# A change to a kernel

A Trainium2 kernel in raw Bass. Each change is traced through the code before it is run; then its result is given, and at the end why.

## The inputs

From the reference program:

~~~python
D_MODEL = 1024
BATCH = 1
SEQ = 256
DEPTH = 1
CHUNK = 64
N_MEM = 256
EPS = 1e-6
SB_HEADS = 8
SB_HEAD_DIM = 64
SB_WIDTH = SB_HEADS * SB_HEAD_DIM
SB_Q_BLOCK = 128
GDN_HEADS = 4
GDN_HEAD_DIM = 128
GDN_WIDTH = GDN_HEADS * GDN_HEAD_DIM
CONV_WIDTH = 4
X_HEADS = 4
X_HEAD_DIM = D_MODEL // X_HEADS
PEER_HEADS = 8
PEER_KEYS = 128
PEER_EXPERTS = PEER_KEYS * PEER_KEYS
PEER_TOPK = 16
PEER_QDIM = 256
PEER_TOKEN_BLOCK = 128
IN_SPLIT_SIZES = (SB_WIDTH, SB_WIDTH, SB_WIDTH, GDN_WIDTH, GDN_WIDTH, GDN_WIDTH, GDN_WIDTH,
                  GDN_HEADS, GDN_HEADS, D_MODEL, D_MODEL)
IN_COLS = 3 * SB_WIDTH + 4 * GDN_WIDTH + 2 * GDN_HEADS + 2 * D_MODEL
GLA_HEADS = 4
GLA_DK = 128
GLA_DV = 128
GLA_LOWRANK = 16
GLA_TAU = 16.0
GLA_QK = GLA_HEADS * GLA_DK
GLA_V = GLA_HEADS * GLA_DV
SGU_GROUPS = 4
SGU_GROUP_DIM = 128
SGU_BLOCK = 128
SGU_W = SGU_GROUPS * SGU_GROUP_DIM
PEER_DKEY = 256
PEER_NKEYS = 128
PEER_EXPERTS_2 = PEER_NKEYS * PEER_NKEYS
def setup_inputs(seed=0):
    out = dict(first_inputs(seed))
    for name, value in second_inputs(seed + 1).items():
        if name != "x":
            out[name + "_2"] = value
    return out
def setup_inputs(seed=0):
    import zlib
    import numpy as np
    out = dict(_drawn_inputs(seed))
    spreads = {}
    factors = {'g_cross': 3.327,
     'g_mem': 2.79,
     'gla_norm_g_2': 67.424,
     'sgu_ln_g_2': 154.462,
     'sgu_ln_b_2': 156.218,
     'sgu_b_2': 74.261,
     'g_peer': 3.065,
     'norm2_g_2': 21.175}
    for name, (base, spread) in spreads.items():
        noise = np.random.default_rng([zlib.crc32(name.encode()), seed]).standard_normal(out[name].shape)
        drawn = base * np.exp(spread * noise) if base else spread * noise
        out[name] = __import__('jax').numpy.asarray(drawn.astype(out[name].dtype))
    for name, factor in factors.items():
        out[name] = (out[name] * factor).astype(out[name].dtype)
    return out
~~~

## The kernel

This version passes the check below. Parts that the changes do not touch are left out, as marked.

~~~python
import itertools
from contextlib import ExitStack
import concourse.bass as bass
from concourse import mybir
ALU = mybir.AluOpType
ACT = mybir.ActivationFunctionType
AX = mybir.AxisListType
F32 = mybir.dt.float32
F32R = mybir.dt.float32r
I32 = mybir.dt.int32
U32 = mybir.dt.uint32
P = 128
S = 256
NT = S // P
D = 1024
KD = D // P
# ... lines 17 to 29 left out
PH, TOPK, NK = 8, 16, 128
LOWRANK = 16
GLA_TAU = 16.0
RAW, SPLIT, PARTS = 4, 2, 2
# ... lines 34 to 36 left out
GAIN_SLOTS = 2
TK_STEPS, TK_PARTS, TK_SHIFTED = 27, 8, 18
RING, VRING = 8, 20
# ... lines 40 to 46 left out
class Signal:
    def __init__(self, sem):
        self.sem, self.base, self.n = sem, 0, 0
    def up(self, by=1):
        self.n += by
        return by
    def at(self, k):
        return self.base + k
class Core:
    def __init__(self, nc, ctx):
        self.nc, self.ctx, self.signals, self.names = nc, ctx, {}, {}
        self.units, self.loaded, self.load_limit, self.query_slot, self.repeated = [], 0, 0, 0, set()
# ... lines 59 to 65 left out
    def sb(self, name, shape, dt=F32, ctx=None, side=None):
        n = self.names[name] = self.names.get(name, 0) + 1
        name = name if n == 1 else f"{name}_{n}"
        return (ctx or self.ctx).enter_context(self.nc.sbuf_tensor(name, shape, dt, side=side))
    def open_layer(self):
        layer = ExitStack()
        self.XNT = tuple(self.sb(n, [P, KD, S], F32R, layer) for n in ("XNT_high", "XNT_low"))
# ... lines 73 to 77 left out
    def load_gains(self, sp):
        while self.gains_loaded < min(len(self.gains), self.gains_used + GAIN_SLOTS):
            k = self.gains_loaded
            sig = self.named(f"gain_in{k % GAIN_SLOTS}")
            sp.dma_start(self.gain[:, k % GAIN_SLOTS, :],
                         self.gains[k].partition_broadcast(P)).then_inc(sig.sem, sig.up(16))
            self.gains_loaded += 1
    def sqrt_table(self):
        sig = self.named("sqrt_table")
        self.nc.scalar.activation(self.unread[:, :], self.ones[:, 0:1], ACT.Sqrt).then_inc(sig.sem, sig.up())
# ... lines 88 to 104 left out
    def loads_of(self, m):
        return sum(1 for i in range(m % RAW, m + 1, RAW) if i not in self.repeated)
    def load_unit(self, sp):
# ... lines 108 to 113 left out
        sig = self.named(f"weights_in{m % RAW}")
        sp.dma_start(self.raw(m).rearrange("p (k n) -> p k n", k=kt), view).then_inc(sig.sem, 16)
        self.loaded += 1
    def reload(self, sp, upto):
        while self.reloads < upto:
            sp.wait_ge(self.named("weights_low").sem, PARTS * (self.reloads + 1))
            self.load_unit(sp)
            self.reloads += 1
    def query_home(self, p, rows):
# ... lines 123 to 129 stand in the diff
        sp.dma_start(self.query_home(p, rows), wq.rearrange("(k p) n -> p k n", p=P)[:, :, p * UNIT_COLS:(p + 1) * UNIT_COLS]
                     ).then_inc(sig.sem, sig.up(16))
    def query_in(self, p):
        return self.named(("first_query_in", "second_query_in", "other_queries_in")[min(p, 2)])
    def part(self, t, m, b):
        n = self.units[m][1] * self.units[m][2] // PARTS
        return t[:, m % SPLIT, b * n:(b + 1) * n]
# ... lines 137 to 139 left out
    def high(self, act, upto):
        while self.high_parts < upto:
            m, b = divmod(self.high_parts, PARTS)
            if b == 0:
                act.wait_ge(self.named(f"weights_in{m % RAW}").sem, 16 * self.loads_of(m))
                if m >= SPLIT:
                    act.wait_ge(self.named("projected").sem, self.used_at[m - SPLIT])
            self.nc.scalar.activation(self.part(self.w_hi, m, b), self.raw_part(m, b),
                                      ACT.Copy).then_inc(self.named("weights_high").sem, 1)
            self.high_parts += 1
    def low(self, v, upto):
        while self.low_parts < upto:
            m, b = divmod(self.low_parts, PARTS)
            v.wait_ge(self.named("weights_high").sem, self.low_parts + 1)
            self.nc.vector.tensor_tensor(self.part(self.w_lo, m, b), self.raw_part(m, b), self.part(self.w_hi, m, b).bitcast(F32),
                                         ALU.subtract).then_inc(self.named("weights_low").sem, 1)
            self.low_parts += 1
# ... lines 157 to 159 left out
class Filler:
    def __init__(self, K, src, units, dsts):
        self.K, self.src, self.units, self.dsts = K, src, units, dsts
        self.out = K.named("filled")
        self.out_base, self.chunk, self.evacuations = self.out.n, 0, 0
        done = K.named("projected")
        for u, m in enumerate(units):
            K.used_at[m] = done.n + u + 1
    def matmuls(self, pe, chunks):
        K = self.K
        ps, mm = K.ps, K.nc.tensor.matmul
        done = K.named("projected")
        for _n in range(min(chunks, CHUNKS * len(self.units) - self.chunk)):
            u, part = divmod(self.chunk, CHUNKS)
            m, (c, quarter) = self.units[u], divmod(part, CHUNKS // 2)
            hi, lo = K.split_weights(m)
            if part == 0 and u >= 2:
                pe.wait_ge(self.out.sem, self.out_base + u - 1)
            if c == 0 and quarter % 2 == 0:
                pe.wait_ge(K.named("weights_low").sem, PARTS * m + quarter // 2 + 1)
            for i in (2 * quarter, 2 * quarter + 1):
                for p, (w, x) in enumerate(((hi, self.src[0]), (hi, self.src[1]), (lo, self.src[0]))):
                    last = mm(ps[:, 6 + u % 2, c * S:(c + 1) * S], w[:, i, c * P:(c + 1) * P], x[:, i, :],
                              start=i == 0 and p == 0, stop=i == KD - 1 and p == 2)
            if part == CHUNKS - 1:
                last.then_inc(done.sem, done.up())
            self.chunk += 1
# ... lines 187 to 192 left out
class SecondTile:
    def __init__(self, K, src, units, dst):
        self.K, self.src, self.units, self.dst = K, src, units, dst
        self.out, self.done = K.named("evacuated_vec"), K.named("projected")
        self.base, self.chunk, self.added = self.done.n, 0, 0
        for u, (m, _col) in enumerate(units):
            K.used_at[m] = self.base + u + 1
    def matmuls(self, pe, chunks):
        K = self.K
        for _n in range(min(chunks, KD * len(self.units) - self.chunk)):
            u, i = divmod(self.chunk, KD)
            m = self.units[u][0]
            hi, lo = K.split_weights(m)
            if i == 0 and u >= 2:
                pe.wait_ge(self.out.sem, self.out.at(u - 1))
            if i % (KD // PARTS) == 0:
                pe.wait_ge(K.named("weights_low").sem, PARTS * m + i // (KD // PARTS) + 1)
            for p, (w, x) in enumerate(((hi, self.src[0]), (hi, self.src[1]), (lo, self.src[0]))):
                last = K.nc.tensor.matmul(K.ps[:, 6 + u % 2, 0:UNIT_COLS], x[:, i, P:2 * P], w[:, i, :],
                                          start=i == 0 and p == 0, stop=i == KD - 1 and p == 2)
            if i == KD - 1:
                last.then_inc(self.done.sem, self.done.up())
            self.chunk += 1
    def add(self, v):
        u = self.added
        c = self.units[u][1]
        v.wait_ge(self.done.sem, self.base + u + 1)
# ... lines 220 to 222 left out
class Setup:
    def __init__(self, K, A):
        self.K, self.A = K, A
# ... lines 226 to 232 left out
    def keep(self, ap, pattern, base, channel, op=ALU.is_ge, fillv=0.0):
        self.K.nc.gpsimd.wait_ge(self.chk.sem, self.chk.n)
        self.K.nc.gpsimd.affine_select(out=ap, in_=ap, compare_op=op, fill=fillv, base=base, pattern=pattern,
                                       channel_multiplier=channel).then_inc(self.chk.sem, self.chk.up())
    def first(self):
        K, A, nc = self.K, self.A, self.K.nc
# ... lines 239 to 255 left out
        K, A = self.K, self.A
# ... lines 257 to 268 left out
        for _n in range(1, RAW):
            K.load_unit(sp)
    def transposes(self, pe):
        K, nc, ps = self.K, self.K.nc, self.K.ps
# ... lines 273 to 278 left out
        K, nc, ps = self.K, self.K.nc, self.K.ps
# ... lines 280 to 283 left out
    def exponent(self, act):
        K, sig = self.K, self.K.named("gate_exp")
        act.wait_ge(self.params_in.sem, 16 * 7)
        K.nc.scalar.activation(K.a_exp[:, :], K.a_log[:, :], ACT.Exp).then_inc(sig.sem, sig.up())
    def constants(self, pool):
        K, chk, fill, keep, g = self.K, self.chk, self.fill, self.keep, self.K.nc.gpsimd
# ... lines 290 to 313 left out
        g.iota(K.iota16i[:, :], [[1, TOPK]], base=0, channel_multiplier=0).then_inc(chk.sem, chk.up())
# ... lines 315 to 326 left out
def cols_jobs(K, units, src, dst, op, engine, arg=None, scale=1.0):
# ... lines 328 to 340 left out
def rows_jobs(K, units, src, dst, op, engine, scale=1.0, tiles=NT):
# ... lines 342 to 347 left out
def stage_project(K, jobs, splits=(), split_waits={}, conv=None, norm_next=False, sigmoid=None, queries=None,
# ... lines 349 to 351 left out
    done, e_act, e_vec, step, wlo, s_hi, s_lo, padded, taps, silu, gate = (K.named(n) for n in (
# ... lines 353 to 364 left out
    def evacuated(eng, upto):
        a = sum(1 for j in jobs[:upto] if j[8] == "A")
        if a:
            eng.wait_ge(e_act.sem, e_act.at(a))
        if upto - a:
            eng.wait_ge(e_vec.sem, e_vec.at(upto - a))
# ... lines 371 to 379 left out
        K.used_at[jobs[j][1]] = done.n + j + 1
    prefetch = last_unit + 1 if queries else min(last_unit + 2, K.load_limit)
    with nc.Block() as block:
        @block.sync
        def _(sp):
# ... lines 385 to 389 left out
            if queries:
                wq, rows, ahead = queries
# ... lines 392 to 407 left out
        def _(pe):
            for j, (kind, n, src, off, m, k, dst, op, e, arg, scale) in enumerate(jobs):
# ... lines 410 to 413 left out
                if kind == "N":
                    T, half = divmod(n_jobs.index(j), 2)
# ... lines 416 to 420 left out
                    last.then_inc(done.sem, done.up())
# ... lines 422 to 444 left out
                last.then_inc(done.sem, done.up())
        @block.scalar
        def _(act):
# ... lines 448 to 459 left out
            for j, (kind, n, src, off, m, k, dst, op, e, arg, scale) in enumerate(jobs):
# ... lines 461 to 470 left out
                if kind == "N":
                    T, half = divmod(n_jobs.index(j), 2)
                    act.wait_ge(done.sem, done.at(j + 1))
# ... lines 474 to 480 left out
                if e == "A":
                    act.wait_ge(done.sem, done.at(j + 1))
# ... lines 483 to 494 left out
        def _(v):
# ... lines 496 to 521 left out
            for j, (kind, n, src, off, m, k, dst, op, e, arg, scale) in enumerate(jobs):
# ... lines 523 to 537 left out
                if kind == "N":
                    i = n_jobs.index(j)
                    T, half = divmod(i, 2)
# ... lines 541 to 547 left out
                if e == "V":
                    v.wait_ge(done.sem, done.at(j + 1))
# ... lines 550 to 569 left out
def stage_stick_breaking(K, qT, kT, v_rows, o_pair, fill):
# ... lines 571 to 574 left out
    A, R = G * S, G * (S + P)
# ... lines 576 to 578 left out
    with ExitStack() as ctx, nc.Block() as block:
# ... lines 580 to 649 left out
        def _(act):
# ... lines 651 to 671 left out
            for g in range(NG):
                act.wait_ge(o_ps.sem, o_ps.at(g + 1))
                ac.activation(o_pair[0][:, 2 * g:2 * g + 2, :], ps[:, 2 * g:2 * g + 2, 0:S], ACT.Copy).then_inc(o_out.sem, o_out.up())
        @block.vector
        def _(v):
# ... lines 677 to 685 left out
            for g in range(NG):
                v.wait_ge(o_out.sem, o_out.at(g + 1))
                ve.tensor_tensor(o_pair[1][:, 2 * g:2 * g + 2, :], ps[:, 2 * g:2 * g + 2, 0:S],
                                 o_pair[0][:, 2 * g:2 * g + 2, :].bitcast(F32), ALU.subtract).then_inc(o_low.sem, o_low.up())
# ... lines 690 to 703 left out
def stage_delta_rule(K, cv, gzT, ba, o_pair, fill, gate, x_rows):
# ... lines 705 to 708 left out
    with ExitStack() as ctx, nc.Block() as block:
        def sb(name, shape, dt=F32):
            return K.sb("gd_" + name, shape, dt, ctx)
        def pairs(t):
            return t[:, :, :, :].rearrange("p t h c -> p (t h) c")
        def half(b):
# ... lines 715 to 717 left out
        kr, vr = sb("kr", [P, NT, GH, P]), sb("vr", [P, NT, GH, P])
# ... lines 719 to 786 left out
        def _(v):
# ... lines 788 to 841 left out
            for n in range(1, len(LEVELS)):
# ... lines 843 to 851 left out
                if n <= NT:
                    T = n - 1
                    ve.tensor_tensor(vb[:, T, :, :], vr[:, T, :, :], bc(beta[:, T, :], P), ALU.mult).then_inc(rhs.sem, rhs.up())
# ... lines 855 to 897 left out
        def _(act):
# ... lines 899 to 907 left out
            for T in range(NT):
                act.wait_ge(rows_ps.sem, rows_ps.at(T + 1))
                ac.activation(vr[:, T, :, :], bank4(4 + T), ACT.Copy).then_inc(rows_out.sem, rows_out.up())
# ... lines 911 to 971 left out
            for T in range(NT):
                tt = slice(T * P, (T + 1) * P)
                act.wait_ge(o_gated.sem, o_gated.at(T + 1))
                ac.activation(o_pair[0][:, :, tt], oT[:, :, tt], ACT.Copy).then_inc(o_high.sem, o_high.up())
# ... lines 976 to 979 left out
        def _(pe):
# ... lines 981 to 1011 left out
            for n, (ready, done) in enumerate(((k_n, gram_k), (q_n, gram_q))):
# ... lines 1013 to 1019 left out
                last.then_inc(done.sem, done.up())
# ... lines 1021 to 1093 left out
            for n in range(NCH):
# ... lines 1095 to 1119 left out
                for h in range(GH):
# ... lines 1121 to 1123 left out
                    last = mm(o, u_[half(b), T, h, :], e_up[half(b), T, h, :], start=n == 0, stop=True)
                last.then_inc(o_ps.sem, o_ps.up())
                if n == 2 or n == NCH - 1:
# ... lines 1127 to 1129 left out
                    pe.wait_ge(o_sq.sem, o_sq.at(t + 1))
                    if t == 0:
                        pe.wait_ge(w_out.sem, w_out.at(2))
# ... lines 1133 to 1139 stand in the diff
    sc = float(XD) ** -0.5
    f = fill.units
    s_ps, mx, nmx, ex, den, w_rdy, wt_ps, wt_out, o_ps, o_out, o_low = (sg(n) for n in (
        "att_scores", "x_max", "x_neg_max", "softmax_exp", "softmax_inverse_sum", "att_weights", "transposed_psum", "transposed_vec",
        "heads_out_psum", "heads_out", "operand_low"))
    with ExitStack() as ctx, nc.Block() as block:
        pr = K.sb("x_p", [P, XH, NT, NM], ctx=ctx)
        pT = K.sb("x_pT", [P, XH, NM // P, S], ctx=ctx)
        m_ = K.sb("x_m", [P, XH, NT], ctx=ctx)
# ... lines 1149 to 1154 stand in the diff
            mm = nc.tensor.matmul
            def scores(h):
                pe.wait_ge(fill.out.sem, fill.out_base + h + 1)
                if h >= 2:
                    pe.wait_ge(ex.sem, ex.at(NT * (h - 1)))
                for T in range(NT):
                    for c in range(2):
                        last = mm(ps[:, h % 2, T * NM:(T + 1) * NM], qT[:, 2 * h + c, T * P:(T + 1) * P], kT[:, 2 * h + c, :],
# ... lines 1163 to 1193 left out
        def _(v):
# ... lines 1195 to 1209 left out
            def low(h):
                v.wait_ge(o_out.sem, o_out.at(h + 1))
                ve.tensor_tensor(o_pair[1][:, 2 * h:2 * h + 2, :], ps[:, 4 + h % 2, :].rearrange("p (c s) -> p c s", s=S),
                                 o_pair[0][:, 2 * h:2 * h + 2, :].bitcast(F32), ALU.subtract).then_inc(o_low.sem, o_low.up())
# ... lines 1214 to 1256 left out
def stage_gla_sgu(K, qT, kr, vr, rT, alT, suT, sv, ya_pair, yb_pair, fill):
# ... lines 1258 to 1265 left out
    with ExitStack() as ctx, nc.Block() as block:
        def sb(name, shape, dt=F32):
            return K.sb("gl_" + name, shape, dt, ctx)
# ... lines 1269 to 1326 left out
        def _(v):
# ... lines 1328 to 1384 left out
            for n, (y, pair) in enumerate(((ybT, yb_pair), (yaT, ya_pair))):
                v.wait_ge(y_high.sem, y_high.at(n + 1))
                ve.tensor_tensor(pair[1][:, :, :], y[:, :, :], pair[0][:, :, :].bitcast(F32), ALU.subtract).then_inc(vs.sem, vs.up())
            K.low(v, PARTS * (f[-1] + 1) + 1)
        @block.scalar
        def _(act):
# ... lines 1391 to 1424 left out
            for n, (y, pair) in enumerate(((ybT, yb_pair), (yaT, ya_pair))):
                act.wait_ge(y_made.sem, y_made.at(1 + n))
                ac.activation(pair[0][:, :, :], y[:, :, :], ACT.Copy).then_inc(y_high.sem, y_high.up())
# ... lines 1428 to 1431 left out
def stage_peer(K, rows, sk, nkeys, sk_dma, table_u, table_v, gelu, after, second, queries, out=None):
# ... lines 1433 to 1435 left out
    HEADS = NT * PH
    ROWS = HEADS * TOPK
    PER_T = PH * TOPK
# ... lines 1439 to 1445 left out
    u_used, pe_used, vec_used = sg("u_used"), sg("v_used_pe"), sg("v_used_vec")
    u_in = [sg(f"u_in{g}") for g in range(RING)]
    v_in = [sg(f"v_in{g}") for g in range(VRING)]
# ... lines 1449 to 1451 left out
    with ExitStack() as ctx, nc.Block() as block:
        def sb(name, shape, dt=F32):
            return K.sb("ex_" + name, shape, dt, ctx)
        more_rows = sb("v", [P, VRING - RING, D])
        scores = sb("scores", [P, NT, 2 * PH * NK])
        idx = sb("idx", [P, NT, PH * TOPK], I32)
# ... lines 1458 to 1466 left out
        qT = sb("query", [P, 2, 2, S])
        xT = sb("xT", [P, KD, S])
        ub = K.wring.rearrange("p a b -> p (a b)").rearrange("p (r d) -> p r d", d=D)
        first_row = 2 * K.query_slot
# ... lines 1471 to 1482 left out
        def square(act, T, k):
# ... lines 1484 to 1489 left out
            nc.scalar.activation(rows_out[:, T, :], rows_in[:, T, :], ACT.Square, scale=float(D) ** -0.5,
# ... lines 1491 to 1501 left out
            nc.vector.scalar_tensor_tensor(out=rows_out[:, T, :], in0=rows_in[:, T, :], scalar=tiv[:, q:q + 1],
                                           in1=K.gain[:, n % GAIN_SLOTS, :], op0=ALU.mult, op1=ALU.mult).then_inc(normed.sem, normed.up())
# ... lines 1504 to 1517 stand in the diff
        def home_free(pool, p):
            pool.wait_ge(q_ps.sem, q_ps.at(p + NT + 1))
# ... lines 1520 to 1524 left out
            return j >= FIRST_LAST and j - FIRST_LAST in LAST_VEC
        def on_tensor(j):
# ... lines 1527 to 1533 stand in the diff
                if p in (2, 3):
                    sp.wait_ge(wlo.sem, PARTS * (second.units[p][0] + 1))
                K.load_query(sp, queries[0], p, rows)
            K.reloads = second.units[-1][0] + 1
# ... lines 1538 to 1546 left out
            else:
                sp.wait_ge(u_used.sem, u_used.at(ROWS))
# ... lines 1549 to 1552 left out
        def _(v):
            ve = nc.vector
            def top_k(g, part):
# ... lines 1556 to 1613 left out
                else:
# ... lines 1615 to 1621 left out
                    ve.tensor_copy(idx[:, T, h * TOPK + n:(h + 1) * TOPK], sel[:, 0, n:]).then_inc(picked.sem, 1)
            def first_picks():
                hs = scores[:, 0, 0:2 * NK].rearrange("p (a n) -> p a n", a=2)
                n = EARLY
                sums = c2[:, 0:n * n]
                same = eq[:, :, 0:n, 0:n]
                def after(n):
                    v.wait_ge(tk.sem, tk.at(n))
                v.wait_ge(s_out.sem, s_out.at(1))
                for a in range(2):
                    ve.max(tv[:, a, 0:n], hs[:, a, :]).then_inc(tk.sem, 1)
                for a in range(2):
                    after(a + 1)
                    ve.max_index(ti[:, a, 0:n], tv[:, a, 0:n], hs[:, a, :]).then_inc(tk.sem, 1)
                ve.tensor_tensor(sums.rearrange("p (a b) -> p a b", a=n), tv[:, 0, 0:n].unsqueeze(2).to_broadcast([P, n, n]),
                                 tv[:, 1, 0:n].unsqueeze(1).to_broadcast([P, n, n]), ALU.add).then_inc(tk.sem, 1)
                after(5)
                ve.max(bv[:, 0:n], sums).then_inc(tk.sem, 1)
                ve.tensor_copy(tf[:, :, 0:n], ti[:, :, 0:n]).then_inc(tk.sem, 1)
                after(6)
                ve.max_index(bp[:, 0:n], bv[:, 0:n], sums).then_inc(tk.sem, 1)
                after(8)
                ve.tensor_scalar(pp[:, 0, 0:n], bp[:, 0:n], 3, None, ALU.logical_shift_right).then_inc(tk.sem, 1)
                ve.tensor_scalar(pp[:, 1, 0:n], bp[:, 0:n], n - 1, None, ALU.bitwise_and).then_inc(tk.sem, 1)
                after(10)
                ve.tensor_copy(pf[:, :, 0:n], pp[:, :, 0:n]).then_inc(tk.sem, 1)
                after(11)
                for a in range(2):
                    ve.tensor_tensor(same[:, a, :, :], pf[:, a, 0:n].unsqueeze(2).to_broadcast([P, n, n]),
                                     K.iota16[:, 0:n].unsqueeze(1).to_broadcast([P, n, n]), ALU.is_equal).then_inc(tk.sem, 1)
                for a in range(2):
                    after(12 + a)
                    ve.tensor_tensor(same[:, a, :, :], same[:, a, :, :], tf[:, a, 0:n].unsqueeze(1).to_broadcast([P, n, n]),
                                     ALU.mult).then_inc(tk.sem, 1)
                after(15)
                ve.tensor_reduce(sel[:, :, 0:n], same, AX.X, ALU.add).then_inc(tk.sem, 1)
                after(16)
                ve.scalar_tensor_tensor(out=sel[:, 0, 0:n], in0=sel[:, 0, 0:n], scalar=float(NK), in1=sel[:, 1, 0:n],
                                        op0=ALU.mult, op1=ALU.add).then_inc(tk.sem, 1)
                after(17)
                ve.tensor_copy(idx[:, 0, 0:n], sel[:, 0, 0:n]).then_inc(picked.sem, 1)
# ... lines 1663 to 1670 left out
            def columns(T):
                v.wait_ge(t_ps.sem, t_ps.at(2 * T + 2))
                ve.tensor_copy(xT[:, 4:8, T * P:(T + 1) * P],
                               ps[:, 2 * NT + 2 * T + 1, :].rearrange("p (k t) -> p k t", k=4)).then_inc(t_vec.sem, t_vec.up())
# ... lines 1675 to 1683 left out
            def add_tokens(T):
                v.wait_ge(pe_used.sem, pe_used.at(on_tensor(PER_T * (T + 1))))
# ... lines 1686 to 1697 stand in the diff
                top_k(0, part)
            normalise(1)
            for part in range(3, 6):
                top_k(0, part)
            columns(1)
            for part in range(6, TK_PARTS):
                top_k(0, part)
            for g in range(HEADS):
                for s in range(TOPK):
                    i = g * TOPK + s
                    u_arrived(v, i)
                    if i >= 2:
                        v.wait_ge(u_used.sem, u_used.at(i - 1))
                    if i % PER_T == 0:
                        v.wait_ge(x_ps.sem, x_ps.at(g // PH + 1))
                    ve.scalar_tensor_tensor(out=uj[i % 2], in0=u_row(i), scalar=1.0, in1=tokens(g // PH),
                                            op0=ALU.mult, op1=ALU.mult, accum_out=hidden[:, g % 2, s:s + 1]).then_inc(u_used.sem, 1)
# ... lines 1715 to 1728 left out
            for n, s in enumerate(LAST_VEC):
# ... lines 1730 to 1733 left out
                ve.scalar_tensor_tensor(out=K.X[:, NT - 1, :], in0=value_slot(v_slot(j)), scalar=weight[:, (HEADS - 1) % 2, s:s + 1],
# ... lines 1735 to 1740 left out
        def _(act):
            def query(k):
# ... lines 1743 to 1746 left out
                nc.scalar.activation(qT[:, k % 2, :, t0 * P:t1 * P],
                                     ps[:, query_bank(k), :].rearrange("p (c t) -> p c t", c=2)[:, :, t0 * P:t1 * P],
                                     ACT.Copy).then_inc(q_out.sem, 1)
# ... lines 1750 to 1755 stand in the diff
            def gate_exp(g):
                act.wait_ge(tk.sem, tk.at(TK_EARLY + TK_STEPS * g + TK_SHIFTED))
# ... lines 1758 to 1762 left out
            def first_square(T):
                if T:
                    act.wait_ge(second.out.sem, second.out.at(len(second.units)))
                nc.scalar.activation(K.XN[:, T, :], K.X[:, T, :], ACT.Square, scale=float(D) ** -0.5,
# ... lines 1767 to 1774 left out
            def columns(T):
                act.wait_ge(t_ps.sem, t_ps.at(2 * T + 1))
# ... lines 1777 to 1788 stand in the diff
            first_square(1)
            query(1)
# ... lines 1791 to 1793 left out
            columns(1)
# ... lines 1795 to 1802 left out
            for g in range(HEADS):
                act.wait_ge(u_used.sem, u_used.at(TOPK * (g + 1)))
# ... lines 1805 to 1815 left out
                for k in range(after):
                    if g == PH + 2 + 2 * k:
# ... lines 1818 to 1824 left out
        def _(pool):
            def gather_u(i):
# ... lines 1827 to 1841 stand in the diff
                    if on_vector(j - VRING):
                        pool.wait_ge(vec_used.sem, vec_used.at(LAST_VEC.index(j - VRING - FIRST_LAST) + 1))
                    else:
# ... lines 1845 to 1857 stand in the diff
                    gather_v(j)
                    j += 1
                gather_u(i)
            for j in range(j, ROWS):
                gather_v(j)
        @block.tensor
        def _(pe):
            mm = nc.tensor.matmul
            def query(k):
                p, t0, t1 = step(k)
                w = K.query_home(p, rows)
# ... lines 1869 to 1892 left out
            def keys(b):
                if b == 0:
                    pe.wait_ge(sk_dma.sem, sk_dma.at(0))
                elif b == 1:
                    pe.wait_ge(second.out.sem, second.out.at(len(second.units)))
                elif b > 2:
# ... lines 1899 to 1902 left out
            def columns(T):
                pe.wait_ge(normed.sem, normed.at(T + 1))
                if T:
                    pe.wait_ge(sk_out.sem, sk_out.at(nb))
                for half in range(2):
                    for k in range(4):
# ... lines 1909 to 1916 stand in the diff
            second.matmuls(pe, 2)
            score(0)
            second.matmuls(pe, KD * len(second.units))
# ... lines 1920 to 1923 left out
            columns(1)
# ... lines 1925 to 1929 left out
            for j in range(ROWS):
                if on_vector(j):
                    continue
                T, n = j // PER_T, on_tensor(j)
                pe.wait_ge(dia.sem, dia.at(n + 1))
                v_arrived(pe, j)
                if j == PER_T:
                    pe.wait_ge(s_out.sem, s_out.at(QSTEPS))
                ends = j == PER_T - 1 or n == ROWS - len(LAST_VEC) - 1
                for c in range(2):
                    last = mm(ps[:, 2 * T + c, :], diag[:, n % DIAGS, :], value_slot(v_slot(j))[:, c * BANK:(c + 1) * BANK],
                              start=j % PER_T == 0, stop=ends)
                last.then_inc(pe_used.sem, 1)
        for sig, by in ((tk, TK_EARLY + TK_STEPS * HEADS), (picked, HEADS + 1), (u_used, ROWS), (pe_used, ROWS - len(LAST_VEC)),
                        (vec_used, len(LAST_VEC)), (dia, ROWS - len(LAST_VEC)), (out_r, NT), (x_ps, NT), (g_exp, HEADS), (g_inv, HEADS),
# ... lines 1945 to 1956 stand in the diff
    with ExitStack() as root:
        K = Core(nc, root)
        sb = K.sb
        K.X = sb("X", [P, NT, D])
        K.XN = sb("XN", [P, NT, D])
        K.wring = sb("wring", [P, RAW, UNIT])
        K.gain = sb("gain", [P, GAIN_SLOTS, D])
        K.ident, K.ones, K.neg_ones, K.neg_tri, K.upper, K.lower, K.same = (
            sb(name, [P, P]) for name in ("ident", "ones", "neg_ones", "neg_tri", "upper", "lower", "same"))
        K.in_chunk = sb("in_chunk", [P, 2, P])
        K.id64, K.up64, K.low64 = (sb(name, [P, CH]) for name in ("id64", "up64", "low64"))
        K.level64 = sb("level64", [P, len(LEVELS), CH])
        K.eps, K.unread = sb("eps", [P, 1]), sb("unread", [P, 1])
        K.iota16i, K.iota16 = sb("iota16i", [P, TOPK], I32), sb("iota16", [P, TOPK])
        K.NPROW = TAPS * 3 * GH + 1 + GH
        K.prow, K.pcol = sb("prow", [64, P]), sb("pcol", [P, 64])
        K.gdn_gain = K.pcol[:, TAPS * 3 * GH:TAPS * 3 * GH + 1]
        K.gla_gain = K.pcol[:, TAPS * 3 * GH + 1:K.NPROW]
        K.wgu = sb("wgu", [LOWRANK, GW])
        K.a_log, K.a_exp, K.dt_bias = sb("a_log", [P, GH]), sb("a_exp", [P, GH]), sb("dt_bias", [P, GH])
        K.sgu_wT = sb("sgu_wT", [P, GH, P])
        K.gains = [A[n] for n in ("g_mix", "g_mem", "g_cross", "g_peer", "g_final", "norm1_g", "norm2_g", "final_g")]
# ... lines 1979 to 1985 left out
        u_mix = add(A["w_mix_out"], 0, D)
        u_ckv, u_cq, u_co = add(A["w_ckv"], 0, 2 * D), add(A["w_cq"], 0, D), add(A["w_co"], 0, D)
# ... lines 1988 to 1990 left out
        u_gate2 = add(W2, gates2, GW) + add(W2, gates2 + D, D) + add(W2, gates2 + GW, GW)
        u_up2 = add(A["w_branch_a"], 0, D, BANK), add(A["w_branch_b"], 0, D, BANK)
        u_out2 = add(A["w_out"], 0, D)
        u_out2 += K.repeat_units(u_out2[0:2])
        K.load_limit = u_q2[0]
# ... lines 1996 to 1998 left out
        def split_pair(name, chunks, ctx):
            return sb(name + "_high", [P, chunks, S], F32R, ctx), sb(name + "_low", [P, chunks, S], F32R, ctx)
        def second_tile(units):
# ... lines 2002 to 2008 stand in the diff
                out = rows_jobs(K, out_units[0:RAW], pm, K.X, "add", "V", tiles=1 if queries else NT)
                if norm:
# ... lines 2011 to 2013 left out
                splits = [(gA[:, 2 * j:2 * j + 2, :], pm[0][:, 2 * j:2 * j + 2, :], pm[1][:, 2 * j:2 * j + 2, :], pairs + j + 1)
                          for j in range(pairs)]
                stage_project(K, jobs, splits, {(n, 2 * j): j + 1 for j in range(pairs)}, norm_next=queries is not None,
                              sigmoid=gB, queries=queries, norm=norm, extra=extra)
        with ExitStack() as c:
            gates = sb("gates", [P, 2 * KD, S], ctx=c)
            gA, gB = gates[:, 0:KD, :], gates[:, KD:2 * KD, :]
            o_sb, o_g = split_pair("o_sb", GH, c), split_pair("o_g", GH, c)
            with ExitStack() as c2:
# ... lines 2023 to 2025 left out
                with ExitStack() as c3:
# ... lines 2027 to 2029 left out
                    with ExitStack() as c4:
                        raw = sb("raw", [P, 3 * GH, S + TAPS - 1], ctx=c4)
                        K.sgu_raw, K.level = sb("sgu_raw", [P, GH, P], ctx=c4), sb("level", [P, len(LEVELS), P], ctx=c4)
                        jobs = cols_jobs(K, u_conv, K.XNT, raw[:, :, TAPS - 1:], "scale", "V")
                        parts = [2 * NT + j for j in (1, 3, 5, 7, 9, 11)]
                        jobs += cols_jobs(K, u_sb[0:2], K.XNT, sq_, ACT.Copy, "A", scale=float(SB_DIM) ** -0.5)
                        jobs += cols_jobs(K, u_sb[2:4], K.XNT, sk_, ACT.Copy, "A")
                        jobs += rows_jobs(K, u_sb[4:6], K.XNT, sv_r, ACT.Copy, "A")
                        jobs += cols_jobs(K, u_gz, K.XNT, gz, ACT.Silu, "A")
                        jobs += rows_jobs(K, u_ba, K.XNT, ba, "scale", "V")
                        stage_project(K, NORM_JOBS + jobs, conv=(raw, cv, parts), setup=setup,
                                      norm=(K.X, K.XN, K.XNT, (0, 0), 2 * NT, K.named("x_in")))
                    fill = Filler(K, K.XNT, u_gate1, [gates[:, 2 * u:2 * u + 2, :] for u in range(KD)])
                    stage_stick_breaking(K, sq_, sk_, sv_r, o_sb, fill)
                stage_delta_rule(K, cv, gz, ba, o_g, fill, gA, A["x"].rearrange("(t p) d -> p t d", p=P))
            sk_dma, mem_in, rows_dma = K.named("keys_in"), K.named("mem_in"), K.named("second_rows_in")
# ... lines 2046 to 2051 stand in the diff
                sp.dma_start(mem[:, :, :], A["mem"].rearrange("(t p) d -> p t d", p=P)).then_inc(mem_in.sem, mem_in.up(16))
                sp.dma_start(sk1[:, :, :], A["peer_subkeys"].rearrange("c n d -> n c d")).then_inc(sk_dma.sem, sk_dma.up(16))
                for i, n in enumerate(("peer_k1", "peer_k2")):
                    sp.dma_start(sk2[:, i, :], A[n]).then_inc(sk_dma.sem, sk_dma.up(16))
            merge(u_up1, u_mix, o_sb, o_g, gA, gB, norm=(mem, mem, memT, mem_in), extra=loads)
        with ExitStack() as c:
            c.enter_context(keys)
            c.enter_context(rows2)
            with ExitStack() as c2:
                qT, kT = sb("xa_q", [P, KD, S], ctx=c2), sb("xa_k", [P, KD, S], ctx=c2)
                vr = mem
                jobs = cols_jobs(K, u_ckv[0:4], memT, kT, ACT.Copy, "A")
                jobs += rows_jobs(K, u_ckv[4:8], memT, vr, "scale", "V")
                jobs[3:3] = NORM_JOBS
                stage_project(K, jobs, norm=(K.X, K.XN, K.XNT, (0, 0), None, None))
# ... lines 2067 to 2080 stand in the diff
            K.X, K.XN = K.XN, K.X
            with ExitStack() as c2:
                K.bgate, K.ln_g, K.ln_b, K.sgu_bias = (sb(n, [P, GW], ctx=c2) for n in ("bgate", "ln_g", "ln_b", "sgu_bias"))
# ... lines 2084 to 2087 left out
                gates = sb("gates2", [P, 2 * KD, S], ctx=c2)
                gA, gB = gates[:, 0:KD, :], gates[:, KD:2 * KD, :]
                ya, yb = split_pair("ya", GH, c2), split_pair("yb", GH, c2)
                with ExitStack() as c3:
# ... lines 2092 to 2094 left out
                    jobs = cols_jobs(K, u_q2, K.XNT, q2, "scale", "V", scale=float(GD) ** -0.5)
                    jobs += rows_jobs(K, u_k2, K.XNT, k2, "scale", "V")
                    jobs += rows_jobs(K, u_v2, K.XNT, v2, "scale", "V")
                    jobs += cols_jobs(K, u_r2, K.XNT, r2, ACT.Silu, "A")
                    jobs += cols_jobs(K, u_al, K.XNT, al[:, :], "scale", "V")
                    jobs += cols_jobs(K, u_su, K.XNT, su, ACT.Gelu_apprx_tanh, "A")
                    jobs += rows_jobs(K, u_sv, K.XNT, sv, ACT.Gelu_apprx_tanh, "A")
                    jobs += cols_jobs(K, u_gate2[0:2], K.XNT, gA[:, 0:4, :], ACT.Sigmoid, "A")
# ... lines 2103 to 2109 stand in the diff
            stage_peer(K, value_rows, sk2, 2, sk_dma, A["peer_u_2"], A["peer_v_2"], ACT.Gelu_apprx_tanh, 1, second,
                       (A["peer_wq"], (1, 2, 3)), out)
_SHAPES = {
    "x": (S, D), "mem": (NM, D), "g_mix": (D,), "w_in": (D, 3 * SB_W + 4 * GW + 2 * GH + 2 * D),
    "gdn_conv": (TAPS, 3 * GW), "gdn_a_log": (GH,), "gdn_dt_bias": (GH,), "gdn_norm_g": (GD,),
    "w_sb_up": (SB_W, D), "w_gdn_up": (GW, D), "w_mix_out": (D, D), "g_cross": (D,), "g_mem": (D,),
    "w_cq": (D, D), "w_ckv": (D, 2 * D), "w_co": (D, D), "g_peer": (D,), "w_pq": (D, 2 * D),
    "peer_subkeys": (2 * PH, NK, P), "peer_u": (NK * NK, D), "peer_v": (NK * NK, D), "g_final": (D,),
    "norm1_g_2": (D,), "w_in_2": (D, 6 * GW + LOWRANK + 2 * D), "w_gate_up_2": (LOWRANK, GW), "b_gate_2": (GW,),
    "gla_norm_g_2": (GW,), "sgu_ln_g_2": (GW,), "sgu_ln_b_2": (GW,), "sgu_w_2": (GH, P, P), "sgu_b_2": (GH, P),
    "w_branch_a_2": (GW, D), "w_branch_b_2": (GW, D), "w_out_2": (D, D), "norm2_g_2": (D,),
    "peer_wq_2": (D, 2 * D), "peer_k1_2": (NK, P), "peer_k2_2": (NK, P), "peer_u_2": (NK * NK, D),
    "peer_v_2": (NK * NK, D), "final_g_2": (D,),
# ... lines 2123 to 2129 left out
    arrays, A = {}, {}
# ... lines 2131 to 2133 left out
        A[name if name in _KEEP or not name.endswith("_2") else name[:-2]] = ap
# ... lines 2135 to 2138 left out
~~~

## The check

Each version is built for the chip and then run in the instruction-level simulator with its race detector on. The run must end, and the outputs must be finite and agree with the reference within bounds. A version can fail by a data race, a semaphore race, a deadlock, NaN or inf, wrong values, a read of memory that it has not written, or a refusal by the build. The simulator fills memory that was never written with NaN and refuses most reads of bytes that still belong to an earlier tile.

## Change 1, to the kernel above

~~~diff
--- before.py
+++ after.py
@@ -123,7 +123,8 @@
         if p < RAW:
             flat = self.wring[:, (self.query_slot + p) % RAW, :]
         else:
-            flat = rows[:, 2 * (p - RAW):2 * (p - RAW) + 2, :].rearrange("p r d -> p (r d)")
+            n = 2 * ((p - RAW) % 2)
+            flat = rows[(p - RAW) // 2][:, n:n + 2, :].rearrange("p r d -> p (r d)")
         return flat.rearrange("p (k n) -> p k n", k=KD)
     def load_query(self, sp, wq, p, rows):
         sig = self.query_in(p)
@@ -1133,7 +1134,7 @@
                     mm(ps[:, 1 + 3 * t, :], K.ones[:, :], osq[:, t, :, :], start=True, stop=True).then_inc(on_ps.sem, on_ps.up())
             fill.matmuls(pe, CHUNKS * len(fill.units))
     K.end_stage()
-def stage_cross_attention(K, qT, kT, v_rows, o_pair, fill):
+def stage_cross_attention(K, qT, kT, v_rows, o_pair, fill, queries):
     nc = K.nc
     ps = K.ps
     sg = K.named
@@ -1149,6 +1150,9 @@
         sm = K.sb("x_s", [P, XH, NT], ctx=ctx)
         @block.sync
         def _(sp):
+            for n, p in enumerate((4, 5)):
+                K.reload(sp, f[0] + n)
+                K.load_query(sp, queries[0], p, queries[1])
             K.reload(sp, f[-1] + 2)
         @block.tensor
         def _(pe):
@@ -1504,14 +1508,27 @@
         def tokens(T):
             return ps[:, 2 * NT + 2 * T:2 * NT + 2 * T + 2, :].rearrange("p b c -> p (b c)")
         def value_slot(n):
-            return more_rows[:, n, :] if n < VRING - RING else rows[:, n - VRING + RING, :]
+            if n < VRING - RING:
+                return more_rows[:, n, :]
+            half, row = divmod(n - VRING + RING, RING // 2)
+            return rows[half][:, row, :]
+        w = 2 * (second.units[2][0] % SPLIT)
+        first_slots = [4 + w, 5 + w, 8 + w, 9 + w, 0, 1]
+        free = [n for n in range(VRING - RING) if n not in first_slots] + first_slots
+        u_slots = {i + 2: n for i, n in enumerate(first_slots)}
         def u_row(i):
-            return value_slot(i) if i < RING else ub[:, (first_row + i) % RING, :]
+            if i < 2:
+                return scores[:, 1, i * D:(i + 1) * D]
+            return value_slot(u_slots[i]) if i in u_slots else ub[:, (first_row + i) % RING, :]
+        def u_signal(i):
+            if i in u_slots:
+                return v_in[u_slots[i]], 1
+            return u_in[i % RING], len([n for n in range(i % RING, i + 1, RING) if n not in u_slots])
         def v_slot(j):
             n = j % VRING
-            return n if n >= VRING - RING else (n + RING) % (VRING - RING)
+            return n if n >= VRING - RING else free[n]
         def u_arrived(v, i):
-            sig, n = (v_in[i], 1) if i < RING else (u_in[i % RING], i // RING)
+            sig, n = u_signal(i)
             v.wait_ge(sig.sem, sig.at(16 * n))
         def step(k):
             return (k % NT, k // NT, k // NT + 1) if k < 2 * NT else (k - NT, 0, NT)
@@ -1527,7 +1544,7 @@
             return j if j < FIRST_LAST else FIRST_LAST + sum(1 for i in range(FIRST_LAST, j) if not on_vector(i))
         def v_arrived(eng, j):
             n = v_slot(j)
-            eng.wait_ge(v_in[n].sem, v_in[n].at(16 * (j // VRING + (2 if n < RING else 1))))
+            eng.wait_ge(v_in[n].sem, v_in[n].at(16 * (j // VRING + (2 if n in first_slots else 1))))
         @block.sync
         def _(sp):
             for p in queries[1]:
@@ -1686,12 +1703,12 @@
                 ve.tensor_tensor(K.X[:, T, :], K.X[:, T, :], ps[:, 2 * T:2 * T + 2, :].rearrange("p b c -> p (b c)"),
                                  ALU.add).then_inc(out_r.sem, 1)
             normalise(0)
+            columns(0)
             K.low(v, PARTS * (second.units[2][0] + 1))
             second.add(v)
+            first_picks()
+            K.low(v, PARTS * (second.units[3][0] + 1))
             second.add(v)
-            columns(0)
-            K.low(v, PARTS * (second.units[3][0] + 1))
-            first_picks()
             second.add(v)
             second.add(v)
             for part in range(3):
@@ -1750,6 +1767,8 @@
             def scored(k):
                 p, t0, t1 = step(k)
                 act.wait_ge(s_ps.sem, s_ps.at(k + 1))
+                if k == NT:
+                    act.wait_ge(u_used.sem, u_used.at(2))
                 nc.scalar.activation(scores[:, t0:t1, 2 * p * NK:2 * (p + 1) * NK],
                                      ps[:, 2 + k % 2, :].rearrange("p (t c) -> p t c", t=NT)[:, t0:t1, :],
                                      ACT.Copy).then_inc(s_out.sem, 1)
@@ -1777,12 +1796,12 @@
                 nc.scalar.activation(xT[:, 0:4, T * P:(T + 1) * P], ps[:, 2 * NT + 2 * T, :].rearrange("p (k t) -> p k t", k=4),
                                      ACT.Copy).then_inc(t_act.sem, t_act.up())
             first_square(0)
-            K.high(act, PARTS * (second.units[2][0] + 1))
             keys(0)
             columns(0)
-            K.high(act, PARTS * (second.units[3][0] + 1))
+            K.high(act, PARTS * (second.units[2][0] + 1))
             query(0)
             scored(0)
+            K.high(act, PARTS * (second.units[3][0] + 1))
             act.wait_ge(t_act.sem, t_act.at(1))
             act.wait_ge(t_vec.sem, t_vec.at(1))
             tokens_out(0)
@@ -1827,15 +1846,14 @@
                 g, s = divmod(i, TOPK)
                 if i == EARLY or s == 0:
                     pool.wait_ge(picked.sem, picked.at(g + 2 if i else 1))
-                sig = u_in[i % RING]
-                if i < RING:
-                    sig = v_in[i]
-                elif i < 2 * RING:
+                if i == 2:
+                    pool.wait_ge(second.done.sem, second.base + 3)
+                if RING <= i < 2 * RING:
                     home_free(pool, (i - RING) // 2)
-                else:
+                elif i >= 2 * RING:
                     pool.wait_ge(u_used.sem, u_used.at(i - RING + 1))
                 nc.gpsimd.indirect_dma_start(u_row(i), None, table_u, bass.IndirectOffsetOnAxis(
-                    ap=idx[:, g // PH, i % PER_T:i % PER_T + 1], axis=0)).then_inc(sig.sem, 16)
+                    ap=idx[:, g // PH, i % PER_T:i % PER_T + 1], axis=0)).then_inc(u_signal(i)[0].sem, 16)
             def gather_v(j):
                 n = v_slot(j)
                 if j >= VRING:
@@ -1845,13 +1863,13 @@
                         pool.wait_ge(pe_used.sem, pe_used.at(on_tensor(j - VRING) + 1))
                 elif n >= VRING - RING:
                     home_free(pool, RAW + (n - VRING + RING) // 2)
-                elif n < RING:
-                    pool.wait_ge(u_used.sem, u_used.at(n + 1))
+                elif n in first_slots:
+                    pool.wait_ge(u_used.sem, u_used.at(first_slots.index(n) + 3))
                 nc.gpsimd.indirect_dma_start(value_slot(n), None, table_v, bass.IndirectOffsetOnAxis(
                     ap=idx[:, j // PER_T, j % PER_T:j % PER_T + 1], axis=0)).then_inc(v_in[n].sem, 16)
-            pool.wait_ge(second.done.sem, second.base + len(second.units))
             for i in range(U_AHEAD):
                 gather_u(i)
+            pool.wait_ge(second.done.sem, second.base + len(second.units))
             j = 0
             for i in range(U_AHEAD, ROWS):
                 if i < ROWS - TOPK or i % 2:
@@ -1909,8 +1927,8 @@
                         last = nc.tensor.transpose(ps[:, 2 * NT + 2 * T + half, k * P:(k + 1) * P],
                                                    K.XN[:, T, (half * 4 + k) * P:(half * 4 + k + 1) * P], K.ident[:, :])
                     last.then_inc(t_ps.sem, t_ps.up())
-            second.matmuls(pe, 2 * KD)
             keys(0)
+            second.matmuls(pe, KD)
             columns(0)
             second.matmuls(pe, 2)
             query(0)
@@ -1945,12 +1963,10 @@
                         (act_r, HEADS), (wts, HEADS), (ready, HEADS),
                         (q_ps, QSTEPS), (q_out, QSTEPS), (s_ps, QSTEPS), (s_out, QSTEPS)):
             sig.up(by)
-        for sig in u_in:
-            sig.up(16 * (ROWS // RING - 1))
+        for i in range(ROWS):
+            u_signal(i)[0].up(16)
         for j in range(ROWS):
             v_in[v_slot(j)].up(16)
-        for sig in v_in[:RING]:
-            sig.up(16)
     K.gains_used = first_gain + 1 + after
     K.end_stage()
 def program(nc, A, out):
@@ -2002,7 +2018,7 @@
             return SecondTile(K, K.XNT, [(units[n], UNIT_COLS * (n % RAW)) for n in (2, 3, 4, 5)], K.X)
         def merge(ups, out_units, pa, pb, gA, gB, queries=None, norm=None, extra=None):
             with ExitStack() as c:
-                pm = K.XNT if queries else split_pair("merged", KD, c)
+                pm = K.XNT
                 jobs = cols_jobs(K, ups[0], pa, gA, "mul", "V")
                 jobs += cols_jobs(K, ups[1], pb, gA, "mul_add", "V", arg=gB)
                 n, pairs = len(jobs), KD // 2
@@ -2046,6 +2062,7 @@
             keys, first_keys, mem_rows, mem_pair, rows1, rows2 = (ExitStack() for _n in range(6))
             sk2 = sb("sk2", [P, 2, P], ctx=keys, side="right")
             sk1 = sb("sk1", [P, 2 * PH, P], ctx=first_keys, side="right")
+            value_rows = [sb("value_rows", [P, RING // 2, D], ctx=rows1, side="right")]
             mem = sb("mem", [P, NT, D], ctx=mem_rows, side="right")
             memT = tuple(sb(n, [P, KD, S], F32R, mem_pair, "right") for n in ("memT_high", "memT_low"))
             def loads(sp):
@@ -2067,14 +2084,14 @@
                 mem_pair.close()
                 pair = K.XNT
                 fill = Filler(K, K.XNT, u_cq, [qT[:, 2 * h:2 * h + 2, :] for h in range(XH)])
-                stage_cross_attention(K, qT, kT, vr, pair, fill)
+                stage_cross_attention(K, qT, kT, vr, pair, fill, (A["w_pq"], value_rows))
                 mem_rows.close()
-                value_rows = sb("value_rows", [P, RING, D], ctx=rows1, side="right")
+                value_rows.append(sb("value_rows", [P, RING // 2, D], ctx=rows1, side="right"))
                 stage_project(K, rows_jobs(K, u_co[0:RAW], pair, K.X, "add", "V", tiles=1), norm_next=True,
-                              queries=(A["w_pq"], value_rows, (4, 5, 6)))
+                              queries=(A["w_pq"], value_rows, (6, 7)))
             second = second_tile(u_co)
             layer.close()
-            stage_peer(K, value_rows, sk1, 2 * PH, sk_dma, A["peer_u"], A["peer_v"], ACT.Gelu, 2, second, (A["w_pq"], (1, 7, 2, 3)))
+            stage_peer(K, value_rows, sk1, 2 * PH, sk_dma, A["peer_u"], A["peer_v"], ACT.Gelu, 2, second, (A["w_pq"], (1, 2, 3)))
             rows1.close()
             first_keys.close()
             layer = K.open_layer()
@@ -2103,7 +2120,7 @@
                     stage_project(K, NORM_JOBS + jobs, norm=(K.X, K.XN, K.XNT, None, 2 * NT, None), extra=second_rows)
                     fill = Filler(K, K.XNT, u_gate2[2:8], [gates[:, c:c + 2, :] for c in (8, 10, 12, 14, 4, 6)])
                     stage_gla_sgu(K, q2, k2, v2, r2, al, su, sv, ya, yb, fill)
-                value_rows = sb("value_rows", [P, RING, D], ctx=rows2, side="right")
+                value_rows = [sb("value_rows", [P, RING // 2, D], ctx=rows2, side="right") for _n in range(2)]
                 merge(u_up2, u_out2, ya, yb, gA, gB, (A["peer_wq"], value_rows, (4, 5, 6, 7)))
             second = second_tile(u_out2)
             layer.close()
~~~

### Trace

1. Hunks in order.
   - `query_home`: `rows` becomes a list of two half tensors.
   - `stage_cross_attention`: new `queries` argument; two `load_query` calls (p=4, 5) between `reload` calls on the sync queue.
   - Peer slot maps: `value_slot`, `u_row`, `u_signal`, `v_slot`, `free`, `first_slots`; then `v_arrived`.
   - Vector order: `columns(0)` and `first_picks()` move up.
   - `scored`: a new wait at k == NT.
   - Scalar order: `keys(0)` and `columns(0)` move before the `high` calls.
   - Pool: new waits; the final `second.done` wait moves behind the first gather loop.
   - Tensor order: `keys(0)` first, then `second.matmuls(pe, KD)`.
   - Signal totals.
   - `merge`: `pm = K.XNT` always.
   - `value_rows` is allocated in halves; the query lists become (6, 7) and (1, 2, 3).

2. Query homes. p=4 gives `rows[0][:, 0:2]`, p=5 `rows[0][:, 2:4]`, p=6 `rows[1][:, 0:2]`, p=7 `rows[1][:, 2:4]`. During cross attention the list has one member, and only p=4, 5 are loaded, so index 0 suffices. `value_slot(12..19)` gives `divmod(0..7, 4)`, the same eight rows. `home_free(pool, RAW + (n - VRING + RING) // 2)` gives p=4 for n=12, 13 and p=7 for n=18, 19, which match.

3. Space and order of release. A half is 4·1024·4 = 16384 bytes per partition. The removed "merged" pair is 2·8·256·4 = 16384, so the first merge is neutral. Afterwards `gates` (16 KiB) and both `o_` pairs (16 KiB) close, while `xa_q` and `xa_k` take 16 KiB; `x_p` and `x_pT` (8 KiB each) come after `mem_pair.close()`. On the right side the order is sk2, sk1, first half, mem, memT. memT and mem close before the second half opens, and `rows1.close()` precedes `first_keys.close()`. The stack order holds.

4. Does `pm = K.XNT` destroy a live operand in the first merge? The gate filler reads XNT, but the delta stage ends with `fill.matmuls(pe, CHUNKS * len(fill.units))` inside its own Block. The up jobs read `o_sb` and `o_g`; the norm in this merge writes `memT`. XNT is next written by `NORM_JOBS` in a later Block. Nothing reads the old contents.

5. Cross-attention loads. `reload(f[0])`, load p=4, `reload(f[0]+1)`, load p=5, then `reload(f[-1]+2)`: the same reload sequence, with two DMAs that wait on nothing. Their target belongs to `value_rows[0]` alone. The increment order on `other_queries_in` stays 4, 5, 6, 7, 2, 3. The wait in the tensor `query` is left out; the second peer layer already used four ahead and then (1, 2, 3).

6. Start of peer, checked for a cycle.
   - Tensor: `keys(0)`, unit 0 (8 chunks), `columns(0)`, 2 chunks of unit 1, query 0, 2 chunks, score 0, the rest.
   - Scalar: square 0, `keys(0)`, `columns(0)`, high of unit 2, query 0, `scored(0)`, high of unit 3.
   - Vector: normalise 0, `columns(0)`, low of unit 2, add 0, `first_picks`, low of unit 3, three adds.
   - High of unit 2 needs projected base+1, which unit 0 gives. `first_picks` needs `s_out` 1, which needs score 0, issued before any chunk of unit 2. High of unit 3 needs unit 1 finished, whose remaining chunks wait on no later vector work. Unit 2 then needs add 0 and low 2; unit 3 needs add 1 and low 3. Every edge points backwards.
   - Could the earlier `keys(0)` meet banks 6 or 7? Before the change it ran while units 0 and 1 sat there awaiting `add`, and only `keys(1)` waits for `second.out`; `columns(0)` writes banks 4 and 5. No new overlap appears.

7. Rows 0 and 1 of the u gathers. `u_row(0)` is `scores[:, 1, 0:1024]`, `u_row(1)` the next 1024; the row has 2·8·128 = 2048 columns. Steps 0 and 1 write T=0. Step 2 is (0, 1, 2), the first write to T=1, and it now waits for `u_used` 2. Later steps follow on the scalar queue, which is strict FIFO. The vector reads of rows 0 and 1 therefore precede the overwrite.
   - Does that wait close a cycle? The vector must pass `top_k(0, ..)`, `normalise(1)` and `columns(1)`. Head 0 of T=0 needs step 0 only. `columns(1)` waits for tensor transposes, and the first u row for `x_ps` 1, from `tokens_out(0)`. Scalar `first_square(1)` and `query(1)` are before step 2 in step order; the lines between are left out. No printed edge makes rows 0 and 1 depend on step 2.

8. Slots of the early gathers. The layer is closed, yet `second.matmuls` still reads XNT and the split weights. By the names, XNT_high and XNT_low fill 16 KiB, and w_hi and w_lo two slots of 8 KiB each. The 48 KiB `more_rows` would lie on them as rows 0-1, 2-3, 4-7 and 8-11; the allocation of the weights is left out. With w = 2·(m % 2) for unit 2, rows 4+w, 5+w, 8+w, 9+w are that unit's high and low slot. Unit 3 uses the other slot. `gather_u(2)` waits for `second.base + 3`, so unit 2's matmuls, which complete in program order as the Trainium skill's TensorE page states, have ended. Gathers 2 to 5 are covered.

9. Gathers 6 and 7 go to rows 0 and 1, over XNT_high, which unit 3 still reads. They need the fourth `done`. The wait for `len(second.units)` stands after `for i in range(U_AHEAD)`. With U_AHEAD = 6 they follow it; with 7 or more they would not. The constant is left out. The six safe rows (two in scores, four in the freed weight slot) followed by exactly those two fit U_AHEAD = 6, but no printed line settles it.

10. Value gathers and counts, for w=0. `free` = 2, 3, 6, 7, 10, 11, 4, 5, 8, 9, 0, 1. j=0..5 follow the full `done` wait. j=6 takes slot 4 and waits for `u_used` 0+3, i.e. u row 2 consumed; j=11 takes slot 1 and waits for 8, u row 7. `v_arrived` asks 16·2 there and 16 elsewhere for the first lap. `u_signal(8)` counts i=0, 8: 2; `u_signal(10)` counts 1, since 2 is in `u_slots`. At i=16 the wait is `u_used` 9, row 8 consumed, for the same ring row. The closing loops add 16 per gather on the same map, so the next layer's bases agree.

11. Weighing. The reordered streams, counts and homes agree on the printed lines. The riskiest new access is `gather_u(6)` into row 0 over XNT_high, which the moved `pool.wait_ge(second.done.sem, second.base + len(second.units))` closes if U_AHEAD is at most 6; a larger value would show as a data race. The scores reuse is closed by `act.wait_ge(u_used.sem, u_used.at(2))`. A pass is the likelier forecast.

Verdict before the run: it passes the check (chance of passing: 77 in 100).

### Result

The version failed with a semaphore race.

~~~text
SemaphoreRace: Pool (I-7047) increments semaphore 212:u_in0 from 16 to 32 and is not ordered after DVE (I-4692)'s wait for it >= 16, which can be met by Pool (I-7010) (incremented it to 16) and also by this update: on hardware the wait may pass after either.
~~~

## Trying a fix

The message says that the Pool update taking `u_in0` from 16 to 32 is not ordered after the DVE wait for 16, which Pool's earlier update to 16 should meet. With change 1, `u_signal(0)` is `u_in[0]` with count 1, and `u_signal(8)` is the same semaphore with count 2. Rows 0 to 7 formerly used `v_in`. `gather_u(8)` waits for `picked` and `home_free(pool, 0)`, neither of which follows `u_arrived(v, 0)`; the `u_used` wait starts only at `2 * RING`. Row 9 repeats this on `u_in[1]`. Rows 10 to 15 are first users. Gathers 8 and 9 must follow the consumption of rows 0 and 1. The existing `u_used.at(i - RING + 1)` supplies that without another semaphore.

~~~diff
--- before.py
+++ after.py
@@ -1851,5 +1851,5 @@
                 if RING <= i < 2 * RING:
                     home_free(pool, (i - RING) // 2)
-                elif i >= 2 * RING:
+                if i >= RING and i - RING not in u_slots:
                     pool.wait_ge(u_used.sem, u_used.at(i - RING + 1))
                 nc.gpsimd.indirect_dma_start(u_row(i), None, table_u, bass.IndirectOffsetOnAxis(
~~~

Gathers 8 and 9 now wait for `u_used` 1 and 2, so their increments follow the DVE waits on `u_in0` and `u_in1`; rows from 16 keep their wait. The added edges should close no cycle: gather 8 already waits for the whole first pick, and rows 0 and 1 need only earlier gathers and `x_ps` 1. Counts and space stay as they were. A second fault behind this one, in the slot overlay or the left-out `U_AHEAD`, is the main risk. Chance of passing: 85 in 100.

The patched version passed the check.

The pass bears out that this order was missing. The message names gather 8's semaphore alone; gather 9 is read from the same code and was not tested apart. On a chip it was not run. The patch cures the fault and gives up overlap: gather 8 waits until row 0 is consumed, and gather 9, with all that Pool issues after it, until row 1 is consumed. "Gathers 8 and 9 must follow the consumption of rows 0 and 1" asks more than the rule: an order after the full arrival of gathers 0 and 1 would do. Separate semaphores for those rows in `u_signal` would also serve. "rows 0 and 1 need only earlier gathers and `x_ps` 1" is false as it stands: DVE first passes `top_k(0, part)`, `normalise(1)` and `columns(1)`. The passing run shows that this closes no cycle.

## Why change 1 failed

A second increment of a semaphore is safe against an earlier wait when it is ordered after that wait, or after the increments which the wait counted. Gather 8 had neither order: Pool issues it after gather 0, but waits neither for gather 0's completion nor for anything that follows DVE's wait. Before the change, `u_in[0]` first rose at i = 8 and next at i = 16, behind `u_used.at(9)`.

On a chip the hazard is real though narrow: the Trainium skill's DMA page says that two DMAs in flight that share a semaphore can fill the count before the first has landed.

The trace in hindsight. Step 10 fell short at "`u_signal(8)` counts i=0, 8: 2". The count is right, but the step took agreement of counts for safety. It then checked i = 16 and never asked which wait orders i = 8 and 9, the only second increments on a `u_in` semaphore outside the `u_used` branch.

The printed condition `if RING <= i < 2 * RING:` gives these two `home_free` and no `u_used` wait. Reading it beside `u_row(0)` and `u_row(1)`, which lie outside `u_slots`, showed the missing edge before the run.

Steps 7 and 11 ordered the reuse of the `scores` bytes through `u_used.at(2)`, but that wait is on the scalar queue and does not hold Pool. The order of the waits around `U_AHEAD`, which step 9 left open, is the same in the patched version, whose check found no fault there. Step 11 was wrong to name `gather_u(6)` as the riskiest new access and to forecast a pass: the fault lay at `gather_u(8)`, in the semaphore and not in the bytes.

To carry over. When a change moves some DMAs onto another semaphore of a ring, take each semaphore's increments after the first and name the wait that orders each after the consumer's wait for the earlier count, or after the increments which that wait counted; matching totals do not show that order.
